# A change to a kernel

A Trainium2 kernel in Tile. Each change is traced through the code before it is run; then its result is given, and at the end why.

## The inputs

From the reference program:

~~~python
D_MODEL = 1024
BATCH = 1
SEQ = 512
DEPTH = 2
D_MIX = D_MODEL
LRU_WIDTH = D_MIX // 2
LRU_BLOCKS = 8
LRU_BLOCK = LRU_WIDTH // LRU_BLOCKS
LRU_CONV = 4
LRU_C = 8.0
RET_HEADS = 4
RET_WIDTH = D_MIX // 4
RET_HEAD_DIM = RET_WIDTH // RET_HEADS
RET_CHUNK = 128
ROPE_BASE = 10000.0
HG_HEADS = 4
HG_WIDTH = D_MIX // 4
HG_HEAD_DIM = HG_WIDTH // HG_HEADS
HG_CHUNK = 64
IN_SPLITS = [LRU_WIDTH, LRU_WIDTH] + [RET_WIDTH] * 4 + [HG_WIDTH] * 4
IN_COLS = sum(IN_SPLITS)
D_FF = ((8 * D_MODEL // 3 + 255) // 256) * 256
FFN_CONV = 3
NORM_EPS = 1e-6
kernel_name = "hymba_style_rglru_retention_hgrn2_convffn"
_drawn_inputs = setup_inputs
def setup_inputs(seed: int = 0) -> dict:
    key = jax.random.key(seed)
    ks = jax.random.split(key, 24)
    f32 = jnp.float32
    nrm = lambda k, shape, s: jax.random.normal(k, shape, f32) * s
    u = jax.random.uniform(ks[9], (DEPTH, LRU_WIDTH), f32, 0.9, 0.999)
    a0 = u ** (1.0 / LRU_C)
    lam = jnp.log(a0) - jnp.log1p(-a0)
    return {
        "x": nrm(ks[0], (BATCH, SEQ, D_MODEL), 1.0),
        "norm1_w": 1.0 + nrm(ks[1], (DEPTH, D_MODEL), 0.02),
        "w_in": nrm(ks[2], (DEPTH, D_MODEL, IN_COLS), D_MODEL ** -0.5),
        "lru_conv_w": nrm(ks[3], (DEPTH, LRU_CONV, LRU_WIDTH), LRU_CONV ** -0.5),
        "lru_conv_b": nrm(ks[4], (DEPTH, LRU_WIDTH), 0.01),
        "lru_wa": nrm(ks[5], (DEPTH, LRU_BLOCKS, LRU_BLOCK, LRU_BLOCK), LRU_BLOCK ** -0.5),
        "lru_ba": nrm(ks[6], (DEPTH, LRU_WIDTH), 0.01),
        "lru_wx": nrm(ks[7], (DEPTH, LRU_BLOCKS, LRU_BLOCK, LRU_BLOCK), LRU_BLOCK ** -0.5),
        "lru_bx": nrm(ks[8], (DEPTH, LRU_WIDTH), 0.01),
        "lru_lambda": lam,
        "ret_norm_w": 1.0 + nrm(ks[10], (DEPTH, RET_WIDTH), 0.02),
        "hg_lower_bounds": nrm(ks[11], (DEPTH, HG_WIDTH), 0.5),
        "hg_norm_w": 1.0 + nrm(ks[12], (DEPTH, HG_WIDTH), 0.02),
        "w_out": nrm(ks[13], (DEPTH, D_MIX, D_MODEL), D_MIX ** -0.5),
        "norm2_w": 1.0 + nrm(ks[14], (DEPTH, D_MODEL), 0.02),
        "ffn_w_up": nrm(ks[15], (DEPTH, D_MODEL, 2 * D_FF), D_MODEL ** -0.5),
        "ffn_conv_w": nrm(ks[16], (DEPTH, FFN_CONV, 2 * D_FF), FFN_CONV ** -0.5),
        "ffn_conv_b": nrm(ks[17], (DEPTH, 2 * D_FF), 0.01),
        "ffn_w_down": nrm(ks[18], (DEPTH, D_FF, D_MODEL), D_FF ** -0.5),
        "final_norm_w": 1.0 + nrm(ks[19], (D_MODEL,), 0.02),
    }
def setup_inputs(seed=0):
    import zlib
    import numpy as np
    out = dict(_drawn_inputs(seed))
    spreads = {}
    factors = {'lru_ba': 64.0,
     'lru_bx': 64.0,
     'ret_norm_w': 6.514,
     'hg_lower_bounds': 2.922,
     'hg_norm_w': 6.799,
     'norm2_w': 2.776,
     'ffn_conv_b': 5.553,
     'final_norm_w': 8.037,
     'lru_conv_b': 4.355}
    for name, (base, spread) in spreads.items():
        noise = np.random.default_rng([zlib.crc32(name.encode()), seed]).standard_normal(out[name].shape)
        drawn = base * np.exp(spread * noise) if base else spread * noise
        out[name] = __import__('jax').numpy.asarray(drawn.astype(out[name].dtype))
    for name, factor in factors.items():
        out[name] = (out[name] * factor).astype(out[name].dtype)
    return out
~~~

## The kernel

This version passes the check below.

~~~python
from contextlib import ExitStack
import concourse.bass as bass
import concourse.tile as tile
from concourse import mybir
from concourse._compat import with_exitstack
F32 = mybir.dt.float32
F32R = mybir.dt.float32r
U8 = mybir.dt.uint8
AF = mybir.ActivationFunctionType
ALU = mybir.AluOpType
PSUM = bass.MemoryType.PSUM
S = 512
D = 1024
DEPTH = 2
KD = D // 128
NC = S // 128
NU = 22
GROUPS = [6, 6, 5, 5]
LEVELS = [1, 2, 4, 8, 16, 32, 64]
EPS = 1e-6
PCOLS = {}
_o = 0
for _n, _w in (
    ("n1", 8), ("n2", 8), ("lcw", 16), ("lcb", 4), ("lba", 4), ("lbx", 4), ("lam", 4),
    ("rnw", 2), ("hnw", 2), ("lb", 2), ("fcw", 132), ("fcb", 44),
):
    PCOLS[_n] = _o
    _o += _w
PL = _o
CCOLS = {}
_o = 0
for _n, _w in (
    ("ident", 128), ("tri", 128), ("kdec", 16), ("hind", 2), ("hmean", 2), ("dmean", 1), ("eps", 1),
    ("cos", S), ("sin", S), ("G0", S), ("G1", S), ("mask", 448),
):
    CCOLS[_n] = (_o, _w)
    _o += _w
CW = _o
CSMALL = CCOLS["cos"][0]
WIN = (
    [("f", 2304), ("f", 2048), ("v", 2560, 0), ("v", 2560, 1), ("f", 2432), ("f", 2176)]
    + [("f", 1024), ("f", 1280), ("v", 1536, 0), ("v", 1536, 1), ("f", 1152), ("f", 1408)]
    + [("f", 128 * j) for j in range(4)]
    + [("f", 1792), ("f", 1920), ("f", 2816), ("f", 2944)]
    + [("f", 512 + 128 * j) for j in range(4)]
)
@with_exitstack
def kernel_body(ctx, tc, x_in, win, wout, wup, wdn, lruw, params, consts, out):
    nc = tc.nc
    V, A, G, T = nc.vector, nc.scalar, nc.gpsimd, nc.tensor
    const = ctx.enter_context(tc.tile_pool(name="const", bufs=1))
    xpool = ctx.enter_context(tc.tile_pool(name="xp", bufs=1))
    xwpool = ctx.enter_context(tc.tile_pool(name="xwp", bufs=1))
    rpool = ctx.enter_context(tc.tile_pool(name="rp", bufs=1))
    rawp = ctx.enter_context(tc.tile_pool(name="raw", bufs=3))
    wp = ctx.enter_context(tc.tile_pool(name="wp", bufs=4))
    mm_ps = ctx.enter_context(tc.tile_pool(name="mm", bufs=5, space=PSUM))
    sm_ps = ctx.enter_context(tc.tile_pool(name="sm", bufs=3, space=PSUM))
    prm = const.tile([128, DEPTH * PL + 8], F32, name="prm")
    nc.scalar.dma_start(out=prm, in_=params)
    x = []
    for k in range(KD):
        t = xpool.tile([128, S], F32, name=f"x{k}")
        nc.scalar.dma_start(out=t, in_=x_in[:, k, :])
        x.append(t)
    csm = const.tile([128, CSMALL], F32, name="csm")
    nc.scalar.dma_start(out=csm, in_=consts[:, 0:CSMALL])
    msk = const.tile([128, len(LEVELS), 64], U8, name="msk")
    mskf = rpool.tile([128, len(LEVELS) * 64], F32, name="sq")
    nc.scalar.dma_start(out=mskf, in_=consts[:, CW - len(LEVELS) * 64:CW])
    V.tensor_copy(out=msk.rearrange("p i r -> p (i r)"), in_=mskf)
    cbig = const.tile([128, 4 * S], F32, name="cbig")
    nc.scalar.dma_start(out=cbig, in_=consts[:, CSMALL:CSMALL + 4 * S])
    def cc(name):
        o, w = CCOLS[name]
        return csm[:, o:o + w] if o < CSMALL else cbig[:, o - CSMALL:o - CSMALL + w]
    ident, tri, kdec = cc("ident"), cc("tri"), cc("kdec")
    hind, hmean, dmean, eps = cc("hind"), cc("hmean"), cc("dmean"), cc("eps")
    gtab = [cc("G0"), cc("G1")]
    def pc(l, name, j=0, n=1):
        o = l * PL + PCOLS[name] + j
        return prm[:, o:o + n]
    def load_w(src):
        w = src.shape[1]
        raw = rawp.tile([128, 1024], F32, name="raw")
        nc.sync.dma_start(out=raw[:, :w], in_=src)
        wh = wp.tile([128, 1024], F32R, name="wh")
        wl = wp.tile([128, 1024], F32R, name="wl")
        A.activation(out=wh[:, :w], in_=raw[:, :w], func=AF.Copy)
        V.tensor_tensor(out=wl[:, :w], in0=raw[:, :w], in1=wh[:, :w].bitcast(F32), op=ALU.subtract)
        return wh, wl
    def mm3(ps, ah, al, bh, bl, start, stop):
        T.matmul(out=ps, lhsT=ah, rhs=bh, start=start, stop=False)
        T.matmul(out=ps, lhsT=ah, rhs=bl, start=False, stop=False)
        T.matmul(out=ps, lhsT=al, rhs=bh, start=False, stop=stop)
    def rsqrt_cols(pool, ps, shape, name):
        sd = pool.tile(shape, F32, name=f"{name}_sd")
        A.activation(out=sd, in_=ps, func=AF.Sqrt, bias=eps)
        rc = pool.tile(shape, F32, name=f"{name}_rc")
        V.reciprocal(out=rc, in_=sd)
        t = pool.tile(shape, F32, name=f"{name}_nt")
        V.tensor_tensor(out=t, in0=rc, in1=rc, op=ALU.mult)
        V.scalar_tensor_tensor(out=t, in0=ps, scalar=EPS, in1=t, op0=ALU.add, op1=ALU.mult)
        V.tensor_scalar(out=t, in0=t, scalar1=-0.5, scalar2=1.5, op0=ALU.mult, op1=ALU.add)
        V.tensor_tensor(out=rc, in0=rc, in1=t, op=ALU.mult)
        return rc
    def rms_cols(ssq, name):
        ps = sm_ps.tile([128, NC], F32, name=f"{name}_ps", tag="sm")
        for c in range(NC):
            T.matmul(out=ps[:, c:c + 1], lhsT=ssq[:, c * 128:(c + 1) * 128], rhs=dmean)
        rc = rsqrt_cols(rpool, ps, [128, NC], "rms")
        rps = sm_ps.tile([128, S], F32, name=f"{name}_rps", tag="sm")
        for c in range(NC):
            T.matmul(out=rps[:, c * 128:(c + 1) * 128], lhsT=rc[:, c:c + 1].to_broadcast([128, 128]), rhs=ident)
        rb = rpool.tile([128, S], F32, name="rb")
        A.activation(out=rb, in_=rps, func=AF.Copy)
        return rc, rb
    def norm(nw, name):
        xh, xl = [], []
        ssq = rpool.tile([128, S], F32, name="ssq")
        for k in range(KD):
            h = xwpool.tile([128, S], F32R, name=f"xh{k}")
            lo = xwpool.tile([128, S], F32R, name=f"xl{k}")
            A.activation(out=h, in_=x[k], func=AF.Copy, scale=nw(k))
            V.scalar_tensor_tensor(out=lo, in0=x[k], scalar=nw(k), in1=h.bitcast(F32),
                                   op0=ALU.mult, op1=ALU.subtract)
            xh.append(h)
            xl.append(lo)
            add_sq(ssq, k)
        rc, rb = rms_cols(ssq, name)
        return xh, xl, rc, rb
    def add_sq(ssq, k):
        if k == 0:
            A.activation(out=ssq, in_=x[0], func=AF.Square)
        else:
            sq = rpool.tile([128, S], F32, name="sq")
            A.activation(out=sq, in_=x[k], func=AF.Square)
            G.tensor_tensor(out=ssq, in0=ssq, in1=sq, op=ALU.add)
    lamc = const.tile([128, DEPTH, 4, 3], F32, name="lamc")
    lbc = const.tile([128, DEPTH, 2, 2], F32, name="lbc")
    def setup_small():
        tp = rpool
        for l in range(DEPTH):
            lam = pc(l, "lam", 0, 4)
            ab = tp.tile([128, 4], F32, name="sp_ab")
            V.tensor_scalar(out=ab, in0=lam, scalar1=-1.0, scalar2=None, op0=ALU.mult)
            rl = tp.tile([128, 4], F32, name="sp_rl")
            V.tensor_scalar(out=rl, in0=ab, scalar1=0.0, scalar2=None, op0=ALU.max)
            V.tensor_tensor(out=ab, in0=ab, in1=lam, op=ALU.max)
            e = tp.tile([128, 4], F32, name="sp_e")
            A.activation(out=e, in_=ab, func=AF.Exp, scale=-1.0)
            z = tp.tile([128, 4], F32, name="sp_z")
            V.tensor_scalar(out=z, in0=e, scalar1=2.0, scalar2=None, op0=ALU.add)
            V.reciprocal(out=z, in_=z)
            V.tensor_tensor(out=z, in0=z, in1=e, op=ALU.mult)
            z2 = tp.tile([128, 4], F32, name="sp_z2")
            V.tensor_tensor(out=z2, in0=z, in1=z, op=ALU.mult)
            s = tp.tile([128, 4], F32, name="sp_s")
            V.tensor_scalar(out=s, in0=z2, scalar1=1.0 / 17.0, scalar2=1.0 / 15.0, op0=ALU.mult, op1=ALU.add)
            for d in (13, 11, 9, 7, 5, 3, 1):
                V.tensor_tensor(out=s, in0=s, in1=z2, op=ALU.mult)
                V.tensor_scalar(out=s, in0=s, scalar1=1.0 / d, scalar2=None, op0=ALU.add)
            V.tensor_tensor(out=s, in0=s, in1=z, op=ALU.mult)
            V.scalar_tensor_tensor(out=s, in0=s, scalar=2.0, in1=rl, op0=ALU.mult, op1=ALU.add)
            for i, f in enumerate((-8.0, -16.0, 8.0)):
                V.tensor_scalar(out=lamc[:, l, :, i], in0=s, scalar1=f, scalar2=None, op0=ALU.mult)
        p0, p1 = pc(0, "lb", 0, 2), pc(1, "lb", 0, 2)
        mx = tp.tile([128, 2], F32, name="sm_m")
        V.tensor_tensor(out=mx, in0=p0, in1=p1, op=ALU.max)
        ex = tp.tile([128, 2, 2], F32, name="sm_e")
        V.tensor_tensor(out=ex[:, 0, :], in0=p0, in1=mx, op=ALU.subtract)
        V.tensor_tensor(out=ex[:, 1, :], in0=p1, in1=mx, op=ALU.subtract)
        A.activation(out=ex, in_=ex, func=AF.Exp)
        V.tensor_tensor(out=mx, in0=ex[:, 0, :], in1=ex[:, 1, :], op=ALU.add)
        V.reciprocal(out=mx, in_=mx)
        for l in range(DEPTH):
            V.tensor_tensor(out=ex[:, l, :], in0=ex[:, l, :], in1=mx, op=ALU.mult)
        V.tensor_tensor(out=ex[:, 1, :], in0=ex[:, 0, :], in1=ex[:, 1, :], op=ALU.add)
        for l in (1, 0):
            V.tensor_tensor(out=lbc[:, l, :, 0], in0=ex[:, l, :], in1=ex[:, 0, :], op=ALU.subtract)
            V.tensor_scalar(out=lbc[:, l, :, 1], in0=lbc[:, l, :, 0], scalar1=-1.0, scalar2=1.0,
                            op0=ALU.mult, op1=ALU.add)
    def mixers(l, xh, xl, rc, rb):
        ms = ExitStack()
        mp = ms.enter_context(tc.tile_pool(name=f"mix{l}", bufs=2, reuse_waits="tile"))
        wsrc = iter(range(len(WIN)))
        lw = mp.tile([128, 2, 4, 128], F32, name="lw", bufs=1)
        nc.sync.dma_start(out=lw, in_=lruw[l])
        def proj():
            wh, wl = load_w(win[l, next(wsrc)])
            ps = mm_ps.tile([128, S], F32, name="pps", tag="mm")
            for k in range(KD):
                sl = slice(k * 128, (k + 1) * 128)
                mm3(ps, wh[:, sl], wl[:, sl], xh[k], xl[k], k == 0, k == KD - 1)
            return ps
        def evac(name, **kw):
            ps = proj()
            t = mp.tile([128, S], F32, name=name, **kw)
            V.tensor_tensor(out=t, in0=ps, in1=rb, op=ALU.mult)
            return t
        def proj_v(name):
            ws = [load_w(win[l, next(wsrc)]) for _ in range(2)]
            v = mp.tile([128, NC, 256], F32, name=name, bufs=1)
            for c in range(NC):
                ps = mm_ps.tile([128, 256], F32, name="vps", tag="mm")
                ts = slice(c * 128, (c + 1) * 128)
                for k in range(KD):
                    wh, wl = ws[k // 4]
                    sl = slice((k % 4) * 256, (k % 4 + 1) * 256)
                    mm3(ps, xh[k][:, ts], xl[k][:, ts], wh[:, sl], wl[:, sl], k == 0, k == KD - 1)
                A.activation(out=v[:, c, :], in_=ps, func=AF.Copy, scale=rc[:, c:c + 1])
            return v
        def head_norm(src, name):
            sq = mp.tile([128, S], F32, name="sq", bufs=1)
            A.activation(out=sq, in_=src, func=AF.Square)
            ps = sm_ps.tile([128, NC, 2], F32, name=f"{name}_ps", tag="sm")
            for c in range(NC):
                T.matmul(out=ps[:, c, :], lhsT=sq[:, c * 128:(c + 1) * 128], rhs=hmean)
            hc = rsqrt_cols(mp, ps, [128, NC, 2], "hn")
            rps = sm_ps.tile([128, S], F32, name=f"{name}_rps", tag="sm")
            for c in range(NC):
                for h in range(2):
                    T.matmul(out=rps[64 * h:64 * h + 64, c * 128:(c + 1) * 128],
                             lhsT=hc[:, c, h:h + 1].to_broadcast([128, 64]), rhs=ident, skip_group_check=True)
            return rps
        def split_y(pool, src, name):
            h = pool.tile([128, S], F32R, name=f"{name}h", bufs=1)
            lo = pool.tile([128, S], F32R, name=f"{name}l", bufs=1)
            A.activation(out=h, in_=src, func=AF.Copy)
            V.tensor_tensor(out=lo, in0=src, in1=h.bitcast(F32), op=ALU.subtract)
            return h, lo
        def gated(on, nw, name):
            g = evac("ev", bufs=3)
            A.activation(out=g, in_=g, func=AF.Silu)
            V.scalar_tensor_tensor(out=g, in0=on, scalar=nw, in1=g, op0=ALU.mult, op1=ALU.mult)
            return split_y(mp, g, name)
        hp = ExitStack()
        hpool = hp.enter_context(tc.tile_pool(name=f"hg{l}", bufs=1, reuse_waits="tile"))
        def level(kt, qp, st, i, s):
            nb = 64 // s
            pl = sm_ps.tile([128, NC, 2, 64], F32, name="hg_pl", tag="sm")
            for c in range(NC):
                rhs = qp[:, :, c * 128:(c + 1) * 128].rearrange("p h (b t s) -> p h b t s", t=2, s=s)[:, :, :, 1, :]
                T.matmul(out=pl[:, c].rearrange("p h (b s) -> p h b s", s=s),
                         lhsT=kt[:, c * 128:(c + 1) * 128], rhs=rhs)
            V.copy_predicated(
                out=st.rearrange("p g (b t s) -> p g b t s", t=2, s=s)[:, :, :, 1, :],
                mask=msk[:, i, :].rearrange("p (b s) -> p b s", s=s).unsqueeze(1).to_broadcast([128, NC * 2, nb, s]),
                data=pl.rearrange("p c h (b s) -> p (c h) b s", s=s),
            )
        def extend(kt, qp, p, s):
            nb = S // (2 * s)
            pv = p[:, 0:2 * nb].rearrange("p (b t) -> p b t", t=2)
            kl = kt.rearrange("p (b t s) -> p b t s", t=2, s=s)[:, :, 0, :]
            G.tensor_tensor(out=kl, in0=kl, in1=pv[:, :, 1:2].to_broadcast([128, nb, s]), op=ALU.mult)
            qr = qp.rearrange("p h (b t s) -> p h b t s", t=2, s=s)[:, :, :, 1, :]
            V.tensor_tensor(out=qr, in0=qr,
                            in1=pv[:, :, 0].unsqueeze(1).unsqueeze(3).to_broadcast([128, 2, nb, s]), op=ALU.mult)
            p2 = hpool.tile([128, S // 2], F32, name="hg_p", bufs=2)
            V.tensor_tensor(out=p2[:, 0:nb], in0=pv[:, :, 0], in1=pv[:, :, 1], op=ALU.mult)
            return p2
        hv = None
        hon = []
        for ft in range(2):
            fp = evac("ev", bufs=3)
            f = hpool.tile([128, S], F32, name="hg_f", bufs=2)
            kt = hpool.tile([128, S], F32, name="hg_k", bufs=2)
            lb, olb = lbc[:, l, ft, 0:1], lbc[:, l, ft, 1:2]
            A.activation(out=f, in_=fp, func=AF.Sigmoid)
            A.activation(out=kt, in_=fp, func=AF.Sigmoid, scale=-1.0)
            V.tensor_scalar(out=f, in0=f, scalar1=olb, scalar2=lb, op0=ALU.mult, op1=ALU.add)
            V.tensor_scalar(out=kt, in0=kt, scalar1=olb, scalar2=None, op0=ALU.mult)
            q = evac("ev", bufs=3)
            A.activation(out=q, in_=q, func=AF.Silu)
            qk = mp.tile([128, S], F32, name="sq", bufs=1)
            G.tensor_tensor(out=qk, in0=q, in1=kt, op=ALU.mult)
            qp = hpool.tile([128, 2, S], F32, name="hg_qp")
            G.memset(qp, 0.0)
            for h in range(2):
                hs = slice(64 * h, 64 * h + 64)
                V.tensor_tensor(out=qp[hs, h, :], in0=q[hs, :], in1=f[hs, :], op=ALU.mult)
            dps = sm_ps.tile([128, NC, 2], F32, name="hg_dps", tag="sm")
            for c in range(NC):
                T.matmul(out=dps[:, c, :], lhsT=qk[:, c * 128:(c + 1) * 128], rhs=hind)
            st = hpool.tile([128, NC * 2, 128], F32, name="hg_st")
            V.tensor_tensor(out=st, in0=dps.rearrange("p c h -> p (c h)").unsqueeze(2).to_broadcast([128, NC * 2, 128]),
                            in1=ident.unsqueeze(1).to_broadcast([128, NC * 2, 128]), op=ALU.mult)
            if hv is None:
                hv = proj_v("hg_v")
            p = f
            for i, s in enumerate(LEVELS):
                level(kt, qp, st, i, s)
                p = extend(kt, qp, p, s)
            ps = sm_ps.tile([128, 2, 2, 128], F32, name="hg_p128", tag="sm")
            for j in range(2):
                c = 2 * j
                T.matmul(out=ps[:, j], lhsT=kt[:, c * 128:(c + 1) * 128], rhs=qp[:, :, (c + 1) * 128:(c + 2) * 128])
            s128 = hpool.tile([128, 2, 2, 128], F32, name="hg_s128")
            A.activation(out=s128, in_=ps, func=AF.Copy)
            p = extend(kt, qp, p, 128)
            s256 = []
            for m in range(2):
                ps = sm_ps.tile([128, 2, 256], F32, name="hg_p256", tag="sm")
                T.matmul(out=ps, lhsT=kt[:, m * 128:(m + 1) * 128], rhs=qp[:, :, 256:512])
                t = hpool.tile([128, 2, 256], F32, name=f"hg_s256_{m}")
                A.activation(out=t, in_=ps, func=AF.Copy)
                s256.append(t)
            ops = sm_ps.tile([128, S], F32, name="hg_o", tag="sm")
            def pv(c, n0, n1, sc, start):
                for h in range(2):
                    d0 = (2 * ft + h) * 64
                    T.matmul(out=ops[64 * h:64 * h + 64, n0:n1], lhsT=hv[:, c, d0:d0 + 64], rhs=sc(h),
                             start=start, stop=False, skip_group_check=True)
            pv(0, 256, 512, lambda h: s256[0][:, h, :], True)
            pv(1, 256, 512, lambda h: s256[1][:, h, :], False)
            pv(0, 128, 256, lambda h: s128[:, 0, h, :], False)
            pv(2, 384, 512, lambda h: s128[:, 1, h, :], False)
            for c in range(NC):
                pv(c, c * 128, (c + 1) * 128, lambda h: st[:, 2 * c + h, :], False)
            o = mp.tile([128, S], F32, name="hg_on")
            A.activation(out=o, in_=ops, func=AF.Copy)
            rps = head_norm(o, "hgn")
            V.tensor_tensor(out=o, in0=o, in1=rps, op=ALU.mult)
            hon.append(o)
        hp.close()
        lp = ExitStack()
        lpool = lp.enter_context(tc.tile_pool(name=f"lr{l}", bufs=1, reuse_waits="tile"))
        def rope(name):
            a = evac("ev", bufs=3)
            sw = mp.tile([128, S], F32, name="rp_s", bufs=1)
            for b in range(4):
                src = (b ^ 1) * 32
                nc.sync.dma_start(out=sw[b * 32:(b + 1) * 32, :], in_=a[src:src + 32, :])
            r = mp.tile([128, S], F32, name=name)
            V.tensor_tensor(out=r, in0=a, in1=cc("cos"), op=ALU.mult)
            G.tensor_tensor(out=sw, in0=sw, in1=cc("sin"), op=ALU.mult)
            V.tensor_tensor(out=r, in0=r, in1=sw, op=ALU.add)
            return r
        rv = None
        ron = []
        for ft in range(2):
            rq = rope("rq")
            rk = rope("rk")
            if rv is None:
                rv = proj_v("rv")
            ops = sm_ps.tile([128, S], F32, name="rt_o", tag="sm")
            for m in range(NC):
                n = S - 128 * m
                sts = []
                for h in range(2):
                    hd = 2 * ft + h
                    hs = slice(64 * h, 64 * h + 64)
                    ps = sm_ps.tile([128, S], F32, name="rt_ps", tag="sm")
                    T.matmul(out=ps[:, :n], lhsT=rk[hs, m * 128:(m + 1) * 128], rhs=rq[hs, m * 128:S])
                    st = mp.tile([128, S], F32, name="rt_st", bufs=3)
                    kd = kdec[:, hd * NC + m:hd * NC + m + 1]
                    V.scalar_tensor_tensor(out=st[:, 0:128], in0=ps[:, 0:128], scalar=kd, in1=tri,
                                           op0=ALU.mult, op1=ALU.mult)
                    if n > 128:
                        A.activation(out=st[:, 128:n], in_=ps[:, 128:n], func=AF.Copy, scale=kd)
                    sts.append(st)
                for h in range(2):
                    d0 = (2 * ft + h) * 64
                    T.matmul(out=ops[64 * h:64 * h + 64, m * 128:S], lhsT=rv[:, m, d0:d0 + 64], rhs=sts[h][:, :n],
                             start=m == 0, stop=False, skip_group_check=True)
            o = mp.tile([128, S], F32, name="rt_on")
            V.tensor_tensor(out=o, in0=ops, in1=gtab[ft], op=ALU.mult)
            rps = head_norm(o, "rtn")
            V.tensor_tensor(out=o, in0=o, in1=rps, op=ALU.mult)
            ron.append(o)
        hl = []
        for j in range(4):
            xr = evac("ev", bufs=3)
            xc = lpool.tile([128, S], F32, name="lr_xc")
            A.activation(out=xc, in_=xr, func=AF.Identity, scale=pc(l, "lcw", 3 * 4 + j), bias=pc(l, "lcb", j))
            for d in (1, 2, 3):
                V.scalar_tensor_tensor(out=xc[:, d:], in0=xr[:, :S - d], scalar=pc(l, "lcw", (3 - d) * 4 + j),
                                       in1=xc[:, d:], op0=ALU.mult, op1=ALU.add)
            gates = []
            for w, b in ((0, "lba"), (1, "lbx")):
                ps = sm_ps.tile([128, S], F32, name="lr_ps", tag="sm")
                T.matmul(out=ps, lhsT=lw[:, w, j, :], rhs=xc)
                g = lpool.tile([128, S], F32, name=f"lr_g{w}")
                A.activation(out=g, in_=ps, func=AF.Sigmoid, bias=pc(l, b, j))
                gates.append(g)
            r, ig = gates
            G.tensor_tensor(out=ig, in0=ig, in1=xc, op=ALU.mult)
            a = lpool.tile([128, S], F32, name="lr_a")
            a2 = lpool.tile([128, S], F32, name="lr_a2")
            A.activation(out=a, in_=r, func=AF.Exp, scale=lamc[:, l, j, 0:1])
            A.activation(out=a2, in_=r, func=AF.Exp, scale=lamc[:, l, j, 1:2])
            A.activation(out=r, in_=r, func=AF.Tanh, scale=lamc[:, l, j, 2:3])
            V.scalar_tensor_tensor(out=a2, in0=a2, scalar=1.0, in1=r, op0=ALU.add, op1=ALU.mult)
            A.activation(out=a2, in_=a2, func=AF.Sqrt)
            G.tensor_tensor(out=a2, in0=a2, in1=ig, op=ALU.mult)
            h = mp.tile([128, S], F32, name="lr_h", bufs=4)
            V.tensor_tensor_scan(out=h, data0=a, data1=a2, initial=0.0, op0=ALU.mult, op1=ALU.add)
            hl.append(h)
        yr = [gated(ron[ft], pc(l, "rnw", ft), f"yr{ft}") for ft in range(2)]
        yh = [gated(hon[ft], pc(l, "hnw", ft), f"yh{ft}") for ft in range(2)]
        yl = []
        for j in range(4):
            g = evac("ev", bufs=3)
            A.activation(out=g, in_=g, func=AF.Gelu_apprx_tanh)
            V.tensor_tensor(out=g, in0=g, in1=hl[j], op=ALU.mult)
            yl.append(split_y(lpool, g, f"yl{j}"))
        y = yl + yr + yh
        order = [4, 5, 6, 7, 0, 1, 2, 3]
        for m in range(KD):
            wh, wl = load_w(wout[l, m])
            ps = mm_ps.tile([128, S], F32, name="ops", tag="mm")
            for i, k in enumerate(order):
                sl = slice(k * 128, (k + 1) * 128)
                mm3(ps, wh[:, sl], wl[:, sl], y[k][0], y[k][1], i == 0, i == KD - 1)
            V.tensor_tensor(out=x[m], in0=x[m], in1=ps, op=ALU.add)
        lp.close()
        ms.close()
    def ffn(l, xh, xl, rb):
        fs = ExitStack()
        fp = fs.enter_context(tc.tile_pool(name=f"ffn{l}", bufs=2, reuse_waits="tile"))
        starts = [sum(GROUPS[:i]) for i in range(len(GROUPS))]
        g_t = {}
        def conv_up(t, name):
            wh, wl = load_w(wup[l, t])
            ps = mm_ps.tile([128, S], F32, name="ups", tag="mm")
            for k in range(KD):
                sl = slice(k * 128, (k + 1) * 128)
                mm3(ps, wh[:, sl], wl[:, sl], xh[k], xl[k], k == 0, k == KD - 1)
            hs = fp.tile([128, S], F32, name="hs")
            V.tensor_tensor(out=hs, in0=ps, in1=rb, op=ALU.mult)
            cv = fp.tile([128, S], F32, name=name)
            A.activation(out=cv, in_=hs, func=AF.Identity, scale=pc(l, "fcw", 88 + t), bias=pc(l, "fcb", t))
            for d in (1, 2):
                V.scalar_tensor_tensor(out=cv[:, d:], in0=hs[:, :S - d], scalar=pc(l, "fcw", (2 - d) * 44 + t),
                                       in1=cv[:, d:], op0=ALU.mult, op1=ALU.add)
            return cv
        def up(gi):
            for t in range(starts[gi], starts[gi] + GROUPS[gi]):
                ga = conv_up(t, "cg")
                A.activation(out=ga, in_=ga, func=AF.Silu)
                va = conv_up(t + NU, "cvv")
                V.tensor_tensor(out=va, in0=ga, in1=va, op=ALU.mult)
                h = fp.tile([128, S], F32R, name="gh", bufs=12)
                lo = fp.tile([128, S], F32R, name="gl", bufs=12)
                A.activation(out=h, in_=va, func=AF.Copy)
                V.tensor_tensor(out=lo, in0=va, in1=h.bitcast(F32), op=ALU.subtract)
                g_t[t] = (h, lo)
        def down(gi):
            n = GROUPS[gi]
            base = starts[gi] * 1024
            for m in range(KD):
                wh, wl = load_w(wdn[l, :, base + m * n * 128:base + (m + 1) * n * 128])
                ps = mm_ps.tile([128, S], F32, name="dps", tag="mm")
                for i in range(n):
                    h, lo = g_t[starts[gi] + i]
                    sl = slice(i * 128, (i + 1) * 128)
                    mm3(ps, wh[:, sl], wl[:, sl], h, lo, i == 0, i == n - 1)
                V.tensor_tensor(out=x[m], in0=x[m], in1=ps, op=ALU.add)
        up(0)
        up(1)
        down(0)
        up(2)
        down(1)
        up(3)
        down(2)
        down(3)
        fs.close()
    for l in range(DEPTH):
        xh, xl, rc, rb = norm(lambda k: pc(l, "n1", k), f"n1_{l}")
        if l == 0:
            setup_small()
        mixers(l, xh, xl, rc, rb)
        xh, xl, rc, rb = norm(lambda k: pc(l, "n2", k), f"n2_{l}")
        ffn(l, xh, xl, rb)
    ssq = rpool.tile([128, S], F32, name="ssq")
    for k in range(KD):
        add_sq(ssq, k)
    rc, rb = rms_cols(ssq, "nf")
    for k in range(KD):
        o = DEPTH * PL + k
        V.scalar_tensor_tensor(out=x[k], in0=x[k], scalar=prm[:, o:o + 1], in1=rb, op0=ALU.mult, op1=ALU.mult)
        nc.sync.dma_start(out=out[:, k, :], in_=x[k])
def _layout(inputs):
    import numpy as np
    a = {k: np.asarray(v) for k, v in inputs.items()}
    def cols(v):
        return v.reshape(-1, 128).T
    def tiles(w):
        k, c = w.shape[0] // 128, w.shape[1] // 128
        return w.reshape(k, 128, c, 128).transpose(2, 1, 0, 3).reshape(c, 128, k * 128)
    x = a["x"][0].T.reshape(KD, 128, S).transpose(1, 0, 2)
    win = []
    for l in range(DEPTH):
        w = a["w_in"][l]
        ts = []
        for e in WIN:
            if e[0] == "f":
                ts.append(tiles(w[:, e[1]:e[1] + 128])[0])
            else:
                h = w[512 * e[2]:512 * e[2] + 512, e[1]:e[1] + 256]
                ts.append(h.reshape(4, 128, 256).transpose(1, 0, 2).reshape(128, 1024))
        win.append(np.stack(ts))
    win = np.stack(win)
    wout = np.stack([tiles(a["w_out"][l]) for l in range(DEPTH)])
    wup = np.stack([tiles(a["ffn_w_up"][l]) for l in range(DEPTH)])
    wdn = []
    for l in range(DEPTH):
        r, parts = 0, []
        for n in GROUPS:
            parts += list(tiles(a["ffn_w_down"][l][r:r + n * 128]))
            r += n * 128
        wdn.append(np.concatenate(parts, axis=1))
    wdn = np.stack(wdn)
    lruw = np.zeros((DEPTH, 128, 2, 4, 128), a["lru_wa"].dtype)
    for i, nm in enumerate(("lru_wa", "lru_wx")):
        for b in range(8):
            o = 64 * (b % 2)
            lruw[:, o:o + 64, i, b // 2, o:o + 64] = a[nm][:, b]
    ps = []
    for l in range(DEPTH):
        ps += [
            cols(a["norm1_w"][l]), cols(a["norm2_w"][l]), cols(a["lru_conv_w"][l].reshape(-1)),
            cols(a["lru_conv_b"][l]), cols(a["lru_ba"][l]), cols(a["lru_bx"][l]), cols(a["lru_lambda"][l]),
            cols(a["ret_norm_w"][l]), cols(a["hg_norm_w"][l]), cols(a["hg_lower_bounds"][l]),
            cols(a["ffn_conv_w"][l].reshape(-1)), cols(a["ffn_conv_b"][l]),
        ]
    ps.append(cols(a["final_norm_w"]))
    params = np.concatenate(ps, axis=1)
    return [x, win, wout, wup, wdn, lruw, params] + _constants()
def _constants():
    import numpy as np
    f = np.float32
    c = np.zeros((128, CW), f)
    def put(name, v):
        o, w = CCOLS[name]
        c[:, o:o + w] = v
    i = np.arange(128)
    put("ident", np.eye(128))
    put("tri", (i[:, None] <= i[None, :]))
    lg = np.log1p(-np.exp2(-5.0 - np.arange(4)))
    kd = np.concatenate([np.exp(-lg[h] * (np.arange(NC)[None, :] * 128 + i[:, None])) * 0.125 for h in range(4)], axis=1)
    put("kdec", kd)
    hi = (i[:, None] // 64 == np.arange(2)[None, :])
    put("hind", hi)
    put("hmean", hi / 64.0)
    put("dmean", 1.0 / D)
    put("eps", EPS)
    inv = f(10000.0) ** (-np.arange(0, 64, 2, dtype=f) / f(64))
    ang = (np.arange(S, dtype=f)[:, None] * inv[None, :]).astype(f).astype(np.float64)
    put("cos", np.cos(ang).T[i % 32])
    put("sin", np.sin(ang).T[i % 32] * np.where(i % 64 < 32, -1.0, 1.0)[:, None])
    for ft in range(2):
        put(f"G{ft}", np.exp(lg[2 * ft + i // 64][:, None] * np.arange(S)[None, :]))
    m = np.zeros((128, len(LEVELS), 64), f)
    r = np.arange(64)
    for j, s in enumerate(LEVELS):
        b = (r // s) * 2 * s
        m[:, j, :] = (i[:, None] >= b[None, :]) & (i[:, None] < b[None, :] + s)
    put("mask", m.reshape(128, -1))
    return [c]
_NAMES = ["x", "win", "wout", "wup", "wdn", "lruw", "params", "consts"]
def kernel(**inputs):
    import numpy as np
    import concourse.bacc as bacc
    from concourse.bass_utils import run_bass_kernel_spmd
    nc = bacc.Bacc("TRN2", target_bir_lowering=False, num_devices=1)
    arrays, args = {}, []
    for name, v in zip(_NAMES, _layout(inputs)):
        v = np.ascontiguousarray(v)
        arrays[f"in_{name}_dram"] = v
        args.append(nc.dram_tensor(f"in_{name}_dram", v.shape, mybir.dt.from_np(v.dtype), kind="ExternalInput").ap())
    args.append(nc.dram_tensor("out_0_dram", (128, KD, S), F32, kind="ExternalOutput").ap())
    with tile.TileContext(nc) as tc:
        kernel_body(tc, *args)
    r = run_bass_kernel_spmd(nc, [arrays], core_ids=[0])
    o = r.results[0]["out_0_dram"]
    return np.ascontiguousarray(o.transpose(1, 0, 2).reshape(D, S).T).reshape(1, S, D)
~~~

## The check

Each version is built for the chip and then run in the instruction-level simulator with its race detector on. The run must end, and the outputs must be finite and agree with the reference within bounds. A version can fail by a data race, a semaphore race, a deadlock, NaN or inf, wrong values, a read of memory that it has not written, or a refusal by the build. The simulator fills memory that was never written with NaN and refuses most reads of bytes that still belong to an earlier tile. Tile gives a tile its slot at its first write; tiles of one tag take their slots in the order in which the code first writes them, while other ready work may be reordered; a deadlock over slots is found when the kernel is built.

## Change 1, to the kernel above

~~~diff
--- before.py
+++ after.py
@@ -39,10 +39,9 @@
 CSMALL = CCOLS["cos"][0]
 WIN = (
     [("f", 2304), ("f", 2048), ("v", 2560, 0), ("v", 2560, 1), ("f", 2432), ("f", 2176)]
+    + [("f", c + 128 * j) for b in (0, 2) for c in (0, 512) for j in (b, b + 1)]
     + [("f", 1024), ("f", 1280), ("v", 1536, 0), ("v", 1536, 1), ("f", 1152), ("f", 1408)]
-    + [("f", 128 * j) for j in range(4)]
-    + [("f", 1792), ("f", 1920), ("f", 2816), ("f", 2944)]
-    + [("f", 512 + 128 * j) for j in range(4)]
+    + [("f", 2816), ("f", 2944), ("f", 1792), ("f", 1920)]
 )
 @with_exitstack
 def kernel_body(ctx, tc, x_in, win, wout, wup, wdn, lruw, params, consts, out):
@@ -57,20 +56,18 @@
     mm_ps = ctx.enter_context(tc.tile_pool(name="mm", bufs=5, space=PSUM))
     sm_ps = ctx.enter_context(tc.tile_pool(name="sm", bufs=3, space=PSUM))
     prm = const.tile([128, DEPTH * PL + 8], F32, name="prm")
-    nc.scalar.dma_start(out=prm, in_=params)
-    x = []
-    for k in range(KD):
-        t = xpool.tile([128, S], F32, name=f"x{k}")
-        nc.scalar.dma_start(out=t, in_=x_in[:, k, :])
-        x.append(t)
     csm = const.tile([128, CSMALL], F32, name="csm")
-    nc.scalar.dma_start(out=csm, in_=consts[:, 0:CSMALL])
+    cbig = const.tile([128, 4 * S], F32, name="cbig")
     msk = const.tile([128, len(LEVELS), 64], U8, name="msk")
-    mskf = rpool.tile([128, len(LEVELS) * 64], F32, name="sq")
-    nc.scalar.dma_start(out=mskf, in_=consts[:, CW - len(LEVELS) * 64:CW])
-    V.tensor_copy(out=msk.rearrange("p i r -> p (i r)"), in_=mskf)
-    cbig = const.tile([128, 4 * S], F32, name="cbig")
-    nc.scalar.dma_start(out=cbig, in_=consts[:, CSMALL:CSMALL + 4 * S])
+    x = [xpool.tile([128, S], F32, name=f"x{k}") for k in range(KD)]
+    def load_x(k):
+        nc.sync.dma_start(out=x[k], in_=x_in[:, k, :])
+    def load_consts():
+        nc.sync.dma_start(out=csm, in_=consts[:, 0:CSMALL])
+        mskf = rpool.tile([128, len(LEVELS) * 64], F32, name="sq")
+        nc.sync.dma_start(out=mskf, in_=consts[:, CW - len(LEVELS) * 64:CW])
+        V.tensor_copy(out=msk.rearrange("p i r -> p (i r)"), in_=mskf)
+        nc.sync.dma_start(out=cbig, in_=consts[:, CSMALL:CSMALL + 4 * S])
     def cc(name):
         o, w = CCOLS[name]
         return csm[:, o:o + w] if o < CSMALL else cbig[:, o - CSMALL:o - CSMALL + w]
@@ -115,7 +112,7 @@
         rb = rpool.tile([128, S], F32, name="rb")
         A.activation(out=rb, in_=rps, func=AF.Copy)
         return rc, rb
-    def norm(nw, name):
+    def norm(nw, name, sq_inline=True):
         xh, xl = [], []
         ssq = rpool.tile([128, S], F32, name="ssq")
         for k in range(KD):
@@ -126,7 +123,11 @@
                                    op0=ALU.mult, op1=ALU.subtract)
             xh.append(h)
             xl.append(lo)
-            add_sq(ssq, k)
+            if sq_inline:
+                add_sq(ssq, k)
+        if not sq_inline:
+            for k in range(KD):
+                add_sq(ssq, k)
         rc, rb = rms_cols(ssq, name)
         return xh, xl, rc, rb
     def add_sq(ssq, k):
@@ -184,8 +185,7 @@
         ms = ExitStack()
         mp = ms.enter_context(tc.tile_pool(name=f"mix{l}", bufs=2, reuse_waits="tile"))
         wsrc = iter(range(len(WIN)))
-        lw = mp.tile([128, 2, 4, 128], F32, name="lw", bufs=1)
-        nc.sync.dma_start(out=lw, in_=lruw[l])
+        lpool = ms.enter_context(tc.tile_pool(name=f"lr{l}", bufs=2, reuse_waits="tile"))
         def proj():
             wh, wl = load_w(win[l, next(wsrc)])
             ps = mm_ps.tile([128, S], F32, name="pps", tag="mm")
@@ -198,9 +198,9 @@
             t = mp.tile([128, S], F32, name=name, **kw)
             V.tensor_tensor(out=t, in0=ps, in1=rb, op=ALU.mult)
             return t
-        def proj_v(name):
+        def proj_v(pool, name):
             ws = [load_w(win[l, next(wsrc)]) for _ in range(2)]
-            v = mp.tile([128, NC, 256], F32, name=name, bufs=1)
+            v = pool.tile([128, NC, 256], F32, name=name, bufs=1)
             for c in range(NC):
                 ps = mm_ps.tile([128, 256], F32, name="vps", tag="mm")
                 ts = slice(c * 128, (c + 1) * 128)
@@ -223,9 +223,9 @@
                     T.matmul(out=rps[64 * h:64 * h + 64, c * 128:(c + 1) * 128],
                              lhsT=hc[:, c, h:h + 1].to_broadcast([128, 64]), rhs=ident, skip_group_check=True)
             return rps
-        def split_y(pool, src, name):
-            h = pool.tile([128, S], F32R, name=f"{name}h", bufs=1)
-            lo = pool.tile([128, S], F32R, name=f"{name}l", bufs=1)
+        def split_y(src, name):
+            h = mp.tile([128, S], F32R, name=f"{name}h", bufs=1)
+            lo = mp.tile([128, S], F32R, name=f"{name}l", bufs=1)
             A.activation(out=h, in_=src, func=AF.Copy)
             V.tensor_tensor(out=lo, in0=src, in1=h.bitcast(F32), op=ALU.subtract)
             return h, lo
@@ -233,7 +233,7 @@
             g = evac("ev", bufs=3)
             A.activation(out=g, in_=g, func=AF.Silu)
             V.scalar_tensor_tensor(out=g, in0=on, scalar=nw, in1=g, op0=ALU.mult, op1=ALU.mult)
-            return split_y(mp, g, name)
+            return split_y(g, name)
         hp = ExitStack()
         hpool = hp.enter_context(tc.tile_pool(name=f"hg{l}", bufs=1, reuse_waits="tile"))
         def level(kt, qp, st, i, s):
@@ -286,7 +286,7 @@
             V.tensor_tensor(out=st, in0=dps.rearrange("p c h -> p (c h)").unsqueeze(2).to_broadcast([128, NC * 2, 128]),
                             in1=ident.unsqueeze(1).to_broadcast([128, NC * 2, 128]), op=ALU.mult)
             if hv is None:
-                hv = proj_v("hg_v")
+                hv = proj_v(hpool, "hg_v")
             p = f
             for i, s in enumerate(LEVELS):
                 level(kt, qp, st, i, s)
@@ -323,15 +323,56 @@
             V.tensor_tensor(out=o, in0=o, in1=rps, op=ALU.mult)
             hon.append(o)
         hp.close()
-        lp = ExitStack()
-        lpool = lp.enter_context(tc.tile_pool(name=f"lr{l}", bufs=1, reuse_waits="tile"))
+        y = {}
+        lw = lpool.tile([128, 2, 4, 128], F32, name="lw", bufs=1)
+        nc.sync.dma_start(out=lw, in_=lruw[l])
+        for b in (0, 2):
+            js = (b, b + 1)
+            xcs, gts, av, uv = {}, {}, {}, {}
+            for j in js:
+                xr = evac("ev", bufs=3)
+                xc = lpool.tile([128, S], F32, name="lr_xc")
+                A.activation(out=xc, in_=xr, func=AF.Identity, scale=pc(l, "lcw", 3 * 4 + j), bias=pc(l, "lcb", j))
+                for d in (1, 2, 3):
+                    V.scalar_tensor_tensor(out=xc[:, d:], in0=xr[:, :S - d], scalar=pc(l, "lcw", (3 - d) * 4 + j),
+                                           in1=xc[:, d:], op0=ALU.mult, op1=ALU.add)
+                xcs[j] = xc
+            for j in js:
+                gts[j] = []
+                for w, bn in ((0, "lba"), (1, "lbx")):
+                    ps = sm_ps.tile([128, S], F32, name="lr_ps", tag="sm")
+                    T.matmul(out=ps, lhsT=lw[:, w, j, :], rhs=xcs[j])
+                    g = lpool.tile([128, S], F32, name=f"lr_g{w}")
+                    A.activation(out=g, in_=ps, func=AF.Sigmoid, bias=pc(l, bn, j))
+                    gts[j].append(g)
+            for j in js:
+                r, ig = gts[j]
+                G.tensor_tensor(out=ig, in0=ig, in1=xcs[j], op=ALU.mult)
+                a = lpool.tile([128, S], F32, name="lr_a")
+                a2 = lpool.tile([128, S], F32, name="lr_a2")
+                A.activation(out=a, in_=r, func=AF.Exp, scale=lamc[:, l, j, 0:1])
+                A.activation(out=a2, in_=r, func=AF.Exp, scale=lamc[:, l, j, 1:2])
+                A.activation(out=r, in_=r, func=AF.Tanh, scale=lamc[:, l, j, 2:3])
+                V.scalar_tensor_tensor(out=a2, in0=a2, scalar=1.0, in1=r, op0=ALU.add, op1=ALU.mult)
+                av[j], uv[j] = a, a2
+            for j in js:
+                A.activation(out=uv[j], in_=uv[j], func=AF.Sqrt)
+                G.tensor_tensor(out=uv[j], in0=uv[j], in1=gts[j][1], op=ALU.mult)
+                V.tensor_tensor_scan(out=gts[j][1], data0=av[j], data1=uv[j], initial=0.0, op0=ALU.mult, op1=ALU.add)
+            gs = [evac("ev", bufs=3) for _ in js]
+            for j, g in zip(js, gs):
+                A.activation(out=g, in_=g, func=AF.Gelu_apprx_tanh)
+                V.tensor_tensor(out=g, in0=g, in1=gts[j][1], op=ALU.mult)
+                y[j] = split_y(g, f"y{j}")
+        rs = ExitStack()
+        rp2 = rs.enter_context(tc.tile_pool(name=f"rt{l}", bufs=2, reuse_waits="tile"))
         def rope(name):
             a = evac("ev", bufs=3)
-            sw = mp.tile([128, S], F32, name="rp_s", bufs=1)
+            sw = rp2.tile([128, S], F32, name="rp_s", bufs=1)
             for b in range(4):
                 src = (b ^ 1) * 32
                 nc.sync.dma_start(out=sw[b * 32:(b + 1) * 32, :], in_=a[src:src + 32, :])
-            r = mp.tile([128, S], F32, name=name)
+            r = rp2.tile([128, S], F32, name=name)
             V.tensor_tensor(out=r, in0=a, in1=cc("cos"), op=ALU.mult)
             G.tensor_tensor(out=sw, in0=sw, in1=cc("sin"), op=ALU.mult)
             V.tensor_tensor(out=r, in0=r, in1=sw, op=ALU.add)
@@ -342,7 +383,7 @@
             rq = rope("rq")
             rk = rope("rk")
             if rv is None:
-                rv = proj_v("rv")
+                rv = proj_v(rp2, "rv")
             ops = sm_ps.tile([128, S], F32, name="rt_o", tag="sm")
             for m in range(NC):
                 n = S - 128 * m
@@ -352,7 +393,7 @@
                     hs = slice(64 * h, 64 * h + 64)
                     ps = sm_ps.tile([128, S], F32, name="rt_ps", tag="sm")
                     T.matmul(out=ps[:, :n], lhsT=rk[hs, m * 128:(m + 1) * 128], rhs=rq[hs, m * 128:S])
-                    st = mp.tile([128, S], F32, name="rt_st", bufs=3)
+                    st = rp2.tile([128, S], F32, name="rt_st", bufs=3)
                     kd = kdec[:, hd * NC + m:hd * NC + m + 1]
                     V.scalar_tensor_tensor(out=st[:, 0:128], in0=ps[:, 0:128], scalar=kd, in1=tri,
                                            op0=ALU.mult, op1=ALU.mult)
@@ -368,52 +409,23 @@
             rps = head_norm(o, "rtn")
             V.tensor_tensor(out=o, in0=o, in1=rps, op=ALU.mult)
             ron.append(o)
-        hl = []
-        for j in range(4):
-            xr = evac("ev", bufs=3)
-            xc = lpool.tile([128, S], F32, name="lr_xc")
-            A.activation(out=xc, in_=xr, func=AF.Identity, scale=pc(l, "lcw", 3 * 4 + j), bias=pc(l, "lcb", j))
-            for d in (1, 2, 3):
-                V.scalar_tensor_tensor(out=xc[:, d:], in0=xr[:, :S - d], scalar=pc(l, "lcw", (3 - d) * 4 + j),
-                                       in1=xc[:, d:], op0=ALU.mult, op1=ALU.add)
-            gates = []
-            for w, b in ((0, "lba"), (1, "lbx")):
-                ps = sm_ps.tile([128, S], F32, name="lr_ps", tag="sm")
-                T.matmul(out=ps, lhsT=lw[:, w, j, :], rhs=xc)
-                g = lpool.tile([128, S], F32, name=f"lr_g{w}")
-                A.activation(out=g, in_=ps, func=AF.Sigmoid, bias=pc(l, b, j))
-                gates.append(g)
-            r, ig = gates
-            G.tensor_tensor(out=ig, in0=ig, in1=xc, op=ALU.mult)
-            a = lpool.tile([128, S], F32, name="lr_a")
-            a2 = lpool.tile([128, S], F32, name="lr_a2")
-            A.activation(out=a, in_=r, func=AF.Exp, scale=lamc[:, l, j, 0:1])
-            A.activation(out=a2, in_=r, func=AF.Exp, scale=lamc[:, l, j, 1:2])
-            A.activation(out=r, in_=r, func=AF.Tanh, scale=lamc[:, l, j, 2:3])
-            V.scalar_tensor_tensor(out=a2, in0=a2, scalar=1.0, in1=r, op0=ALU.add, op1=ALU.mult)
-            A.activation(out=a2, in_=a2, func=AF.Sqrt)
-            G.tensor_tensor(out=a2, in0=a2, in1=ig, op=ALU.mult)
-            h = mp.tile([128, S], F32, name="lr_h", bufs=4)
-            V.tensor_tensor_scan(out=h, data0=a, data1=a2, initial=0.0, op0=ALU.mult, op1=ALU.add)
-            hl.append(h)
-        yr = [gated(ron[ft], pc(l, "rnw", ft), f"yr{ft}") for ft in range(2)]
-        yh = [gated(hon[ft], pc(l, "hnw", ft), f"yh{ft}") for ft in range(2)]
-        yl = []
-        for j in range(4):
-            g = evac("ev", bufs=3)
-            A.activation(out=g, in_=g, func=AF.Gelu_apprx_tanh)
-            V.tensor_tensor(out=g, in0=g, in1=hl[j], op=ALU.mult)
-            yl.append(split_y(lpool, g, f"yl{j}"))
-        y = yl + yr + yh
-        order = [4, 5, 6, 7, 0, 1, 2, 3]
-        for m in range(KD):
-            wh, wl = load_w(wout[l, m])
-            ps = mm_ps.tile([128, S], F32, name="ops", tag="mm")
-            for i, k in enumerate(order):
-                sl = slice(k * 128, (k + 1) * 128)
-                mm3(ps, wh[:, sl], wl[:, sl], y[k][0], y[k][1], i == 0, i == KD - 1)
-            V.tensor_tensor(out=x[m], in0=x[m], in1=ps, op=ALU.add)
-        lp.close()
+        rs.close()
+        def out_proj(part, order):
+            for t in range(4):
+                wh, wl = load_w(wout[l, part, t])
+                for i in range(2):
+                    m = 2 * t + i
+                    ps = mm_ps.tile([128, S], F32, name="ops", tag="mm")
+                    for n, k in enumerate(order):
+                        o = (i * 4 + k % 4) * 128
+                        mm3(ps, wh[:, o:o + 128], wl[:, o:o + 128], y[k][0], y[k][1], n == 0, n == 3)
+                    V.tensor_tensor(out=x[m], in0=x[m], in1=ps, op=ALU.add)
+        out_proj(0, (0, 1, 2, 3))
+        for ft in range(2):
+            y[6 + ft] = gated(hon[ft], pc(l, "hnw", ft), f"y{2 + ft}")
+        for ft in range(2):
+            y[4 + ft] = gated(ron[ft], pc(l, "rnw", ft), f"y{ft}")
+        out_proj(1, (6, 7, 4, 5))
         ms.close()
     def ffn(l, xh, xl, rb):
         fs = ExitStack()
@@ -466,8 +478,13 @@
         down(3)
         fs.close()
     for l in range(DEPTH):
-        xh, xl, rc, rb = norm(lambda k: pc(l, "n1", k), f"n1_{l}")
         if l == 0:
+            nc.sync.dma_start(out=prm, in_=params)
+            for k in range(KD):
+                load_x(k)
+        xh, xl, rc, rb = norm(lambda k: pc(l, "n1", k), f"n1_{l}", sq_inline=l > 0)
+        if l == 0:
+            load_consts()
             setup_small()
         mixers(l, xh, xl, rc, rb)
         xh, xl, rc, rb = norm(lambda k: pc(l, "n2", k), f"n2_{l}")
@@ -501,7 +518,9 @@
                 ts.append(h.reshape(4, 128, 256).transpose(1, 0, 2).reshape(128, 1024))
         win.append(np.stack(ts))
     win = np.stack(win)
-    wout = np.stack([tiles(a["w_out"][l]) for l in range(DEPTH)])
+    wout = np.stack([
+        np.stack([tiles(a["w_out"][l][512 * h:512 * h + 512]).reshape(4, 2, 128, 512).transpose(0, 2, 1, 3).reshape(4, 128, 1024)
+                  for h in range(2)]) for l in range(DEPTH)])
     wup = np.stack([tiles(a["ffn_w_up"][l]) for l in range(DEPTH)])
     wdn = []
     for l in range(DEPTH):
~~~

### Trace

1. The hunks, in order.
   - `WIN`: reorders the 24 input-projection slabs.
   - Startup: `prm`, `csm`, `cbig`, `msk` and `x` are declared. Their DMAs move into `load_x` and `load_consts`, on `nc.sync`.
   - `norm`: gains `sq_inline`, which can place the `add_sq` calls in a second loop.
   - `mixers`: `lpool` opens early with bufs=2; `lw` moves into it; `proj_v` takes a pool, and `hg_v` goes to `hpool`.
   - `split_y`: always uses `mp`, tags `y0h` to `y3l`, bufs=1.
   - LRU: runs before retention, in pairs of j, and the scan output goes into `gts[j][1]`.
   - Retention: temporaries move to the new pool `rt{l}`.
   - Output projection: becomes two `out_proj` halves of four slabs each.
   - Main loop: `prm` and `x` load before the first `norm`, `load_consts()` after it.
   - `_layout`: repacks `wout`.

2. `WIN` against its consumers. The comprehension gives, for b=0, columns 0, 128, 512, 640, and for b=2, columns 256, 384, 768, 896. The LRU loop takes two `xr` projections (0, 128), then two `gs` projections (512, 640), then the same for b=2. Retention takes 1024, 1280, the two halves of 1536, then 1152 and 1408. The gates take `hon` first (2816, 2944), then `ron` (1792, 1920). The count is 6+8+6+4 = 24, so `wsrc` ends exactly and every slab matches its reader.

3. Startup, first trip of the main loop (l=0). Program order is `nc.sync.dma_start(out=prm, in_=params)`, eight `load_x(k)`, `norm(...)`, then `load_consts()`. In `norm`, `A.activation(out=h, in_=x[k], func=AF.Copy, scale=nw(k))` reads `x[k]` and `prm`, and both are written earlier in the trace. The squares write `ssq` and `sq` from `x`. Up to there every operand has a writer.

4. Question: does anything inside that first `norm` need `csm`? The end of `norm`, unchanged, is `rc, rb = rms_cols(ssq, name)`. Its first instruction is `T.matmul(out=ps[:, c:c + 1], lhsT=ssq[:, c * 128:(c + 1) * 128], rhs=dmean)`.
   - `dmean = cc("dmean")`. The small columns run ident 0-127, tri 128-255, kdec 256-271, hind 272-273, hmean 274-275, dmean 276, eps 277, and `CSMALL` is 278. So `dmean` is `csm[:, 276:277]`.
   - Next, `rsqrt_cols` runs `A.activation(out=sd, in_=ps, func=AF.Sqrt, bias=eps)` and reads `csm[:, 277:278]`.
   - Then four matmuls read `rhs=ident`, which is `csm[:, 0:128]`.

5. Who writes `csm` before those reads? The old `nc.scalar.dma_start(out=csm, in_=consts[:, 0:CSMALL])` at the head of the body is deleted. The only remaining writer is `nc.sync.dma_start(out=csm, ...)` in `load_consts`, whose one call follows the return of `norm` for l=0. The `sq_inline=l > 0` argument only moves the `add_sq` calls; `rms_cols` still runs within `norm`.

6. Could reordering put the DMA ahead of the matmul? Tile derives dependencies from access history in trace order. The matmul reading `csm` is traced first and the DMA writing it second, so the pair is a write after a read: the DMA must wait for the matmul. No schedule supplies the bytes first. Moreover `csm` has no slot until its first write, so at the c=0 matmul its operand has neither an address nor contents. The read of never-written memory is certain on every schedule. The remaining places follow briefly.

7. `load_consts` for itself: `mskf` takes tag `sq` of `rpool` (bufs=1) after the eighth `add_sq`. The previous `sq` is released by its GpSimd add, so the slot frees. `msk` is first read in `level`, after this call, and `cbig` in `rope`. `lamc` and `lbc` need only `prm`. Of the moved constants, only `csm` is read too early.

8. The LRU pair, j=0,1. `lr_xc`, `lr_g0`, `lr_g1`, `lr_a` and `lr_a2` have two slots each, and each pair writes two of each. In the b=2 pair, `lr_xc` reuses slots whose last readers are the matmuls and the GpSimd product of the first pair, all traced earlier. `lr_g1` is last read by the `V.tensor_tensor` with `gts[j][1]` before b=2 begins, so no wait runs backwards. In the scan, `out=gts[j][1]` differs from `av[j]` and `uv[j]`; its earlier reader, the GpSimd multiply, also produces `uv[j]`, so it must finish first. The `ev` tag has three slots and two are live at once. This part holds.

9. `y` tags. `y[0]` to `y[3]` hold `y0h` through `y3l` until `out_proj(0, (0, 1, 2, 3))`. Only afterwards does `gated(hon[ft], ..., f"y{2 + ft}")` rewrite y2 and y3, and `ron` rewrite y0 and y1. The old readers come first on TensorE, whose matmuls the Trainium skill's tensor-engine page says start and complete in program order. No circular wait arises.

10. `wout` packing. `tiles` of 512 rows gives (8, 128, 512). The reshape to (4, 2, 128, 512), the transpose to (4, 128, 2, 512) and the flattening put block (i, k) at column (4i+k)·128. The reader uses `o = (i * 4 + k % 4) * 128`: at t=0, i=1, k=6 that is 768, which is block row 2 of half 1, the first HGRN block. `y[6]` holds `hon[0]`, so it matches. Each PSUM group starts at n=0 and stops at n=3, one tile per group.

11. Space in the HGRN phase, per partition: const, `x`, `xh`/`xl`, `rpool`, `raw` and `wp` come to about 110 KiB, `mp` 32, `lpool` 24 (five tags of 4 KiB plus `lw` 4) and `hpool` 28 with `hg_v`. That is near 195 KiB, against about 208 usable on the Trainium skill's SBUF page, so the fit is not in doubt. `rt{l}` opens after `hpool` closes and needs 20.

12. Weighing. The projection order, tag reuse, pairing, packing and space all hold. The one fault is certain and is met in the first `norm` of layer 0: `dmean`, then `eps` and `ident`, are read from `csm` before its only write. If the builder let it through, the bytes would be the NaN fill; if it treats the operand as a tile without a slot, it stops there, possibly as a build-time deadlock. The printed order fits a read of unwritten memory best. The forecast is a failure of that kind.

Verdict before the run: it reads memory that it has not written, or goes out of bounds (chance of passing: 3 in 100).

### Result

The version read memory that it had not written, or went out of bounds.

~~~text
RuntimeError: Attempt to read data for sbuf tensor csm_80 (id: 7) accessed memory that's uninitialized
~~~

## Trying a fix

Step 5 found this fault: `csm_80` is the tile `csm`, whose only write sits in `load_consts`, after the first `norm` has read `dmean`, `eps` and `ident` from it. The repair must load `csm` before that `norm`; `mskf` and `cbig` can stay late.

~~~diff
--- before.py
+++ after.py
@@ -64,5 +64,4 @@
         nc.sync.dma_start(out=x[k], in_=x_in[:, k, :])
     def load_consts():
-        nc.sync.dma_start(out=csm, in_=consts[:, 0:CSMALL])
         mskf = rpool.tile([128, len(LEVELS) * 64], F32, name="sq")
         nc.sync.dma_start(out=mskf, in_=consts[:, CW - len(LEVELS) * 64:CW])
@@ -483,4 +482,5 @@
             for k in range(KD):
                 load_x(k)
+            nc.sync.dma_start(out=csm, in_=consts[:, 0:CSMALL])
         xh, xl, rc, rb = norm(lambda k: pc(l, "n1", k), f"n1_{l}", sq_inline=l > 0)
         if l == 0:
~~~

With the DMA of `csm` written ahead of the first `norm`, its three kinds of read come after their writer, and Tile makes them wait for it. `msk` and `cbig` still have their first readers after `load_consts`. No tile or byte is added, so the space total of about 195 KiB stands. What remains is a fault that the early stop hid, in the LRU pairs, the `y` tags or the packing of `wout`; the counts there match, so passing is likely. Chance of passing: 91 in 100.

The patched version passed the check.

The pass confirms that the one `csm` DMA, traced after the `load_x` calls and before `norm`, cures the fault with no extra ordering; it was not run on a chip. It gives up only the late place of that load, while `mskf` and `cbig` stay in `load_consts`. The head of `kernel_body` would serve too. The pairing, the packing and the two output halves passed together, and no run tested any of them alone.

## Why change 1 failed

The check refuses a plain matmul's read of bytes that nothing has written, as here. Tile takes dependencies from trace order, so a DMA traced after its readers waits for them instead of feeding them. Before the change, the DMA stood at the head of the body, before any `norm`.

The result on a chip would likely be wrong too (not run): by the code, the mean, epsilon and broadcast of the first norm would use whatever bytes SBUF held.

The trace in hindsight. The forecast was right. Step 5 decided it, on the columns counted in step 4, which recount correctly.

Step 1 lists `prm` among the tiles whose DMAs move into `load_x` and `load_consts`; the DMA of `prm` moves into the main loop, as step 3 has it, and the forecast does not depend on it.

Step 6 says the operand "has neither an address nor contents". The second half holds; the first likely does not, since the message reports an attempted read of a placed tensor.

The result settles step 12's open doubt: the outcome is an uninitialized read, neither a build-time deadlock nor a NaN carried onward. The failing run stopped at `csm`, so beyond what the build checks it tested nothing later. The patched version keeps the code of steps 2 and 8 to 11 and passes the check, so no second fault was hidden there that the check finds.

To carry over. When constant loads move into a helper called after a first stage, list every view of the loaded tile that the stage or its callees read, here `dmean`, `eps` and `ident` in `rms_cols`, and check that the DMA is traced before them.
